# A change to a kernel

A Trainium2 kernel in raw Bass. Each change is traced through the code before it is run; then its result is given, and at the end why.

## The inputs

From the reference program:

~~~python
D_MODEL = 1024
BATCH = 1
SEQ = 1024
DEPTH = 1
MEM_LEN = 256
N_MLSTM_HEADS = 4
MLSTM_HEAD_DIM = 128
MLSTM_WIDTH = N_MLSTM_HEADS * MLSTM_HEAD_DIM
CONV_WIDTH = 4
MLSTM_CHUNK = 128
N_DIFF_HEADS = 4
DIFF_QK_DIM = 64
DIFF_V_DIM = 2 * DIFF_QK_DIM
DIFF_WIDTH = N_DIFF_HEADS * DIFF_V_DIM
Q_BLOCK = 128
N_MEM_HEADS = 4
MEM_HEAD_DIM = 128
MEM_WIDTH = N_MEM_HEADS * MEM_HEAD_DIM
MIX_WIDTH = MLSTM_WIDTH + DIFF_WIDTH + MEM_WIDTH
IN_WIDTHS = (MLSTM_WIDTH, MLSTM_WIDTH, MLSTM_WIDTH,
             2 * N_DIFF_HEADS * DIFF_QK_DIM, 2 * N_DIFF_HEADS * DIFF_QK_DIM, DIFF_WIDTH, DIFF_WIDTH,
             MEM_WIDTH, MEM_WIDTH)
IN_WIDTH = 4608
NORM_EPS = 1e-6
_first_inputs = first_inputs
_narrow_inputs = first_inputs
CHUNK = 64
LEFT_CHUNKS = 8
BAND = (LEFT_CHUNKS + 1) * CHUNK
ATT_HEADS = 8
ATT_HEAD_DIM = 64
ATT_WIDTH = ATT_HEADS * ATT_HEAD_DIM
MAX_REL_DIST = 128
SGU_CHUNK = 128
SGU_GROUPS = 4
SGU_WIDTH = 512
SGU_GROUP_DIM = SGU_WIDTH // SGU_GROUPS
def setup_inputs(seed=0):
    out = dict(first_inputs(seed))
    for name, value in second_inputs(seed + 1).items():
        if name != "x":
            out[name + "_2"] = value
    for name, value in third_inputs(seed + 2).items():
        if name != "x":
            out[name + "_3"] = value
    return out
def setup_inputs(seed=0):
    import zlib
    import numpy as np
    out = dict(_drawn_inputs(seed))
    spreads = {}
    factors = {}
    for name, (base, spread) in spreads.items():
        noise = np.random.default_rng([zlib.crc32(name.encode()), seed]).standard_normal(out[name].shape)
        drawn = base * np.exp(spread * noise) if base else spread * noise
        out[name] = __import__('jax').numpy.asarray(drawn.astype(out[name].dtype))
    for name, factor in factors.items():
        out[name] = (out[name] * factor).astype(out[name].dtype)
    return out
~~~

## The kernel

This version passes the check below. Parts that the changes do not touch are left out, as marked.

~~~python
import math
from contextlib import ExitStack
import concourse.bass as bass
from concourse import mybir
from concourse.alu_op_type import AluOpType as ALU
F32 = mybir.dt.float32
F32R = mybir.dt.float32r
ACT = mybir.ActivationFunctionType
AX = mybir.AxisListType.X
P = 128
D = 1024
KB = D // P
# ... lines 13 to 17 left out
TILES = 16
# ... lines 19 to 29 left out
META = 16
LW = T + META
# ... lines 32 to 89 left out
    at = 0
# ... lines 91 to 101 left out
class Line:
    def __init__(self, eng, sem):
        self.eng, self.sem, self.n = eng, sem, 0
# ... lines 105 to 108 left out
    def wait(self, n=None):
        self.eng.wait_ge(self.sem, self.n if n is None else n)
def wait(eng, sem, n):
    if isinstance(n, int) and n <= 0:
        return
    eng.wait_ge(sem, n)
# ... lines 115 to 117 left out
def build(nc, xT, memT, stream, params, wqkv, sgu, bias2, lru_w, metaT, outT, o_scr, h_scr, blocks=(1, 2, 3)):
    TL, WH = plan(blocks)
    NSLOT = len(TL) // TILES
    with ExitStack() as ctx:
# ... lines 122 to 130 left out
        def L(name, n):
            return S(name), LATER[name][1] + n
        def wait_later(eng, name, n):
            if n > 0:
                eng.wait_ge(*L(name, n))
        def S(name):
            if name in LATER:
                name = LATER[name][0]
            if name not in sems:
                sems[name] = ctx.enter_context(nc.semaphore(name))
            return sems[name]
        base = -(-nc.sbuf_base // 32) * 32
        def at(name, offset, shape, dt=F32):
            return nc.alloc_sbuf_tensor_at(name, shape, dt, offset=base + offset)
        ps = ctx.enter_context(nc.psum_tensor("ps", [P, 8 * BANK], F32))
        RAW = at("raw", 0, [P, 2, TILES, P])
# ... lines 147 to 149 left out
        XHI = at("xhi", X, [P, KB, T], F32R)
        XLO = at("xlo", X + 32768, [P, KB, T], F32R)
        C = X + 66560
        PAR = at("par", C, [P, NPARAM])
        A = C + 8512
# ... lines 155 to 162 left out
        NCOL = small("norm_columns", [P, KB])
# ... lines 164 to 166 left out
        def half(quad, ob):
            c = QUAD * (quad % 2) + 2 * BANK * ob
            return ps[:, c:c + 2 * BANK]
        def free(quad):
            return S(f"quad_free{quad % 2}")
        def freed(quad, ob, loop=None):
# ... lines 173 to 179 stand in the diff
                     diag=at(f"{name}_diag", scr + 12 * n, [P, n]))
            applied = nb if gain else 0
# ... lines 182 to 188 stand in the diff
                norm_counts[step] += k
            return N
        def of(N, step, n):
            return S("norm_" + step), N["before"][step] + n
        def norm_square(act, N, b):
            if b >= 2:
                act.wait_ge(*of(N, "add", b - 1))
            dst = N["acc"][:, :] if b == 0 else N["sq"][:, b % 2, :]
            nc.scalar.activation(dst, N["src"](b), ACT.Square).then_inc(S("norm_sq"), 1)
        def norm_add(dve, N, b):
            if b == 0:
                return
            dve.wait_ge(*of(N, "sq", b + 1))
            if b >= 2:
                dve.wait_ge(*of(N, "add", b - 1))
            nc.vector.tensor_tensor(N["acc"][:, :], N["acc"][:, :], N["sq"][:, b % 2, :], ALU.add)\
# ... lines 205 to 207 left out
        def norm_sum(pe, N):
            norm_columns(pe, N)
            norm_spread(pe, N)
        def norm_columns(pe, N):
            pe.wait_ge(*of(N, "add", N["nb"] - 1))
            for j, w in norm_tiles(N):
                mm = nc.tensor.matmul(ps[0:w, N["bank"] + j:N["bank"] + j + 1], N["acc"][:, P * j:P * j + w],
                                      par("ones", 0, 1), start=True, stop=True)
            mm.then_inc(S("norm_sum"), 1)
        def norm_spread(pe, N):
            pe.wait_ge(*of(N, "diag", 1))
            for c in range(0, N["n"], HALF):
                w, rows = min(HALF, N["n"] - c), min(P, N["n"])
                mm = nc.tensor.matmul(ps[:, N["bank"] + c:N["bank"] + c + w], ONES[0:rows, :], N["diag"][0:rows, c:c + w],
                                      start=True, stop=True)
            mm.then_inc(S("norm_inv"), 1)
        def norm_root(act, N):
            act.wait_ge(*of(N, "sum", 1))
            tiles, rows = len(norm_tiles(N)), min(P, N["n"])
            nc.scalar.activation(NCOL[0:rows, 0:tiles], ps[0:rows, N["bank"]:N["bank"] + tiles], ACT.Sqrt, bias=EPSC[0:rows, :],
                                 scale=1.0 / (N["nb"] * P)).then_inc(S("norm_root"), 1)
        def raw_high(act, N, b):
            nc.scalar.activation(N["hi"](b), N["src"](b), ACT.Copy, scale=N["gain"](b)).then_inc(S("norm_hi"), 1)
        def raw_low(dve, N, b):
            dve.wait_ge(*of(N, "hi", b + 1))
            nc.vector.scalar_tensor_tensor(N["lo"](b), N["src"](b), N["gain"](b), N["hi"](b).bitcast(F32),
                                           ALU.mult, ALU.subtract).then_inc(S("norm_lo"), 1)
        def norm_keep(act, N):
            act.wait_ge(*of(N, "inv", 1))
            nc.scalar.activation(N["kept"][:, :], ps[:, N["bank"]:N["bank"] + N["n"]], ACT.Copy).then_inc(S("norm_kept"), 1)
        def norm_diag(dve, N):
            tiles, rows = len(norm_tiles(N)), min(P, N["n"])
            dve.wait_ge(*of(N, "root", 1))
            nc.vector.reciprocal(NCOL[0:rows, 0:tiles], NCOL[0:rows, 0:tiles]).then_inc(S("norm_recip"), 1)
            dve.wait_ge(*of(N, "recip", 1))
            nc.vector.tensor_tensor(N["diag"][0:rows, :].rearrange("p (j t) -> p j t", j=tiles),
# ... lines 244 to 246 left out
        def norm_inv(dve, N):
            norm_diag(dve, N)
            dve.wait_ge(*of(N, "inv", 1))
            return ps[:, N["bank"]:N["bank"] + N["n"]]
        def norm_apply(dve, N, following=None):
            inv = norm_inv(dve, N)
            for b in range(N["nb"] + 1):
                if b < N["nb"]:
                    dst = N["out"](b) if N["out"] else N["sq"][:, b % 2, :]
                    if not N["out"] and b >= 2:
                        dve.wait_ge(*of(N, "lo", b - 1))
                    nc.vector.scalar_tensor_tensor(dst, N["src"](b), N["gain"](b), inv, ALU.mult, ALU.mult)\
# ... lines 259 to 261 left out
                if b >= 1 and not N["out"]:
                    dve.wait_ge(*of(N, "hi", b))
                    nc.vector.tensor_tensor(N["lo"](b - 1), N["sq"][:, (b - 1) % 2, :], N["hi"](b - 1).bitcast(F32),
                                            ALU.subtract).then_inc(S("norm_lo"), 1)
        def norm_again(dve, N, first, end):
# ... lines 267 to 288 stand in the diff
                nc.scalar.activation(N["hi"](b), N["sq"][:, b % 2, :], ACT.Copy).then_inc(S("norm_hi"), 1)
        def slot_start(pe, slot, loop):
            pe.wait_ge(split_done, up(slot + 1, loop))
        def quad_start(pe, quad, loop=None):
            n = 2 * (quad // 2)
# ... lines 294 to 302 stand in the diff
                q = quad + o // o_per_quad
                if o % o_per_quad == 0:
                    quad_start(pe, q, qloop)
                c0 = QUAD * (q % 2) + 2 * BANK * (o % o_per_quad)
                for n, k in enumerate(ks):
                    if before and (o, n) in before:
                        before[o, n]()
                    s, r = slot + t // TILES, (slot + t // TILES) % 2
                    first = t % TILES == 0
                    if first:
# ... lines 313 to 320 stand in the diff
                            mm = nc.tensor.matmul(ps[:, c0 + c:c0 + c + width], w, x(k, a, width),
                                                  start=(n == 0 and m == 0), stop=(n == len(ks) - 1 and m == 2))
# ... lines 323 to 330 stand in the diff
                if o % o_per_quad == o_per_quad - 1:
                    mm.then_inc(quad_ready, 1)
        def down_tiles(pe, where, n, ready, sloop, qloop):
            slot, quad = where
            order = [(o, k) for o in range(4) for k in range(n - 1)] + [(o, n - 1) for o in range(4)]
            order += [(o, k) for o in range(4, 8) for k in range(n)]
            for o, k in order:
                q = quad + o // 2
                if k == 0 and o % 2 == 0:
                    quad_start(pe, q, qloop)
# ... lines 341 to 343 left out
                first = t % TILES == 0
                if first:
                    slot_start(pe, s, sloop)
                if o == 0:
                    pe.wait_ge(*ready(k))
                w_hi, w_lo = WHI[:, r, t % TILES, :], WLO[:, r, t % TILES, :]
                for m, (w, x) in enumerate(((w_hi, hhi), (w_hi, hlo), (w_lo, hhi))):
                    for a, c in ((0, 0), (HALF, BANK)):
                        mm = nc.tensor.matmul(ps[:, c0 + c:c0 + c + HALF], w, x(k, a, HALF),
                                              start=(k == 0 and m == 0), stop=(k == n - 1 and m == 2))
                        if first:
                            mm.then_inc(slot_used, 1)
                        first = False
                if k == n - 1 and o % 2 == 1:
                    mm.then_inc(quad_ready, 1)
        def token_tiles(pe, where, xhi, xlo, nt=NT):
            slot, quad = where
            for i in range(2):
# ... lines 362 to 364 left out
                first = s > 0
                for tt in range(nt):
# ... lines 367 to 370 left out
                    for kk in range(4):
# ... lines 372 to 374 left out
                        for m, (x, w) in enumerate(((xhi, w_hi), (xhi, w_lo), (xlo, w_hi))):
# ... lines 376 to 379 left out
                            first = False
                    if i == 1 and (tt % 4 == 3 or tt == nt - 1):
                        mm.then_inc(quad_ready, 1)
# ... lines 383 to 400 left out
        def _(pool):
            def split(r, loads, done, used):
                pool.wait_ge(raw_loaded[r], loads)
                if used is not None:
                    pool.wait_ge(slot_used, used)
# ... lines 406 to 423 left out
        if 1 in blocks:
            XS = at("x_in", A, [P, KB, T])
            NRM1 = norm_set("n1", lambda b: XS[:, b, :], T, lambda b: par("norm_g", b), A + 32768, WH["x_m"][1],
                            hi=lambda b: XHI[:, b, :], lo=lambda b: XLO[:, b, :])
            PR = at("pre", A, [P, 12, T])
            XCV = PR[:, 0:4, :]
            QT = at("q_t", A + 16384, [P, H1, T])
            KT = at("k_t", A + 32768, [P, H1, T])
# ... lines 432 to 471 left out
            MXH = at("mem_hi", A + 57344, [P, KB, MEM], F32R)
            MXL = at("mem_lo", A + 65536, [P, KB, MEM], F32R)
            MS = at("mem_in", A + 73728, [P, KB, MEM])
            NRMM = norm_set("nm", lambda b: MS[:, b, :], MEM, lambda b: par("mem_norm_g", b), A + 81920, WH["mem_k"][1],
                            hi=lambda b: MXH[:, b, :], lo=lambda b: MXL[:, b, :])
# ... lines 477 to 503 left out
        def pe_block1(pe):
# ... lines 505 to 511 left out
            for n in range(13):
# ... lines 513 to 523 left out
                if n >= 1:
                    m = n - 1
                    src = KT[:, m % 2, :] if m < 4 else (QT if m < 8 else KT)[:, m % 4, :]
# ... lines 527 to 591 left out
            last = WH["v_d"][1] + 1
# ... lines 593 to 642 left out
            last = WH["q_c"][1] + 1
# ... lines 644 to 673 left out
        def act_block1(act):
# ... lines 675 to 744 left out
            for name, dst, scale in (("q_d", QT, -SCD), ("k_d", KD, 1.0)):
                q0 = WH[name][1]
                for b in range(4):
                    q = q0 + b // 2
                    act.wait_ge(quad_ready, q + 1)
                    nc.scalar.activation(dst[:, b, :], half(q, b % 2), ACT.Copy, scale=scale).then_inc(free(q), 1)
            q0 = WH["v_d"][1]
            for s in range(2):
                act.wait_ge(quad_ready, q0 + s + 1)
                for ob in range(2):
                    nc.scalar.activation(VD[:, 4 * s + 2 * ob:4 * s + 2 * ob + 2, :],
                                         half(q0 + s, ob).rearrange("p (t c) -> p t c", t=2), ACT.Copy).then_inc(free(q0 + s), 1)
# ... lines 757 to 759 left out
            for i in range(n_steps + 3):
# ... lines 761 to 767 left out
                if 1 <= i <= n_steps:
# ... lines 769 to 772 left out
                    nc.scalar.activation(PTD[s % 2][:, 0:n], ps[:, 4 * BANK:4 * BANK + n], ACT.Copy).then_inc(S("d_ptk"), 1)
# ... lines 774 to 793 left out
            for b in range(4):
                q = q0 + b // 2
                act.wait_ge(quad_ready, q + 1)
                nc.scalar.activation(KM[:, b, :], half(q, b % 2)[:, 0:MEM], ACT.Copy).then_inc(free(q), 1)
            q0 = WH["mem_v"][1]
            act.wait_ge(quad_ready, q0 + 1)
            nc.scalar.activation(VM[:, :, :], half(q0, 0).rearrange("p (t c) -> p t c", t=2), ACT.Copy).then_inc(free(q0), 2)
            q0 = WH["q_c"][1]
            for b in range(4):
                q = q0 + b // 2
                act.wait_ge(quad_ready, q + 1)
                nc.scalar.activation(QC[:, b, :], half(q, b % 2), ACT.Copy).then_inc(free(q), 1)
            for j in range(NT + 2):
                if j >= 2:
                    act.wait_ge(S("c_pt"), j - 1)
                    wait(act, S("c_o"), j - 2)
                    nc.scalar.activation(PTC[:, :], ps[:, 4 * BANK:6 * BANK], ACT.Copy).then_inc(S("c_ptk"), 1)
# ... lines 811 to 819 left out
            for zb in range(13):
                if zb < 12:
                    q = q0 + zb // 2
                    act.wait_ge(quad_ready, q + 1)
                    wait(act, S("y_done"), zb)
                    nc.scalar.activation(SIL[:, :], half(q, zb % 2), ACT.Silu).then_inc(free(q), 1)
                if 1 <= zb <= 8:
                    act.wait_ge(S("y_done"), zb)
                    nc.scalar.activation(YH[:, zb - 1, :], PR[:, zb - 1, :], ACT.Copy).then_inc(S("y_hi"), 1)
# ... lines 829 to 831 left out
            for zb in range(8, 12):
                act.wait_ge(S("y_done"), zb + 1)
                nc.scalar.activation(YHC[:, zb - 8, :], PR[:, zb, :], ACT.Copy).then_inc(S("y_hi"), 1)
# ... lines 835 to 839 left out
        def dve_block1(dve):
# ... lines 841 to 845 left out
            dve.wait_ge(quad_ready, WH["x_m"][1] + 1)
# ... lines 847 to 1025 left out
            for zb in range(13):
# ... lines 1027 to 1030 left out
                if 1 <= zb <= 8:
                    dve.wait_ge(S("y_hi"), zb)
                    dve.wait_ge(S("y_done"), zb)
                    nc_v.tensor_tensor(YL[:, zb - 1, :], PR[:, zb - 1, :], YH[:, zb - 1, :].bitcast(F32), ALU.subtract)\
                        .then_inc(S("y_lo"), 1)
            for zb in range(8, 12):
                dve.wait_ge(S("y_hi"), zb + 1)
                nc_v.tensor_tensor(YL[:, zb, :], PR[:, zb, :], YHC[:, zb - 8, :].bitcast(F32), ALU.subtract)\
                    .then_inc(S("y_lo"), 1)
            for b in range(KB):
                q = WH["out_1"][1] + b // 2
                dve.wait_ge(quad_ready, q + 1)
                dve.wait_ge(S(f"x_again{b // 2}"), 16)
                nc_v.tensor_tensor(HX[:, b, :], HX[:, b, :], half(q, b % 2), ALU.add).then_inc(free(q), 1)
                if b >= 1:
                    norm_add(dve, NRMF, b - 1)
            norm_add(dve, NRMF, KB - 1)
            norm_apply(dve, NRMF, NRM2 if 2 in blocks else None)
        HH = at("hidden_hi", A + 49152, [P, 4, T], F32R)
        HL = at("hidden_lo", A + 65536, [P, 4, T], F32R)
        FA = at("ff_act", A + 32768, [P, 2, T])
# ... lines 1052 to 1070 stand in the diff
                eng.wait_ge(S("f3_x"), up(blocks_before + j + 1, loop and (loop[0], 4)))
        def act_group(act, k, n, up_quad, blocks_before, loop, N=None):
# ... lines 1073 to 1108 stand in the diff
                made(dve, k, j, up_quad, blocks_before, loop, first)
                dve.wait_ge(S(k + "_hi"), up(blocks_before + j + 1, bl))
                nc.vector.tensor_tensor(HL[:, j, :], FT[:, j % 2, :], HH[:, j, :].bitcast(F32), ALU.subtract)\
# ... lines 1112 to 1117 stand in the diff
                    norm_add(dve, N, b - 1)
            if N:
                norm_add(dve, N, KB - 1)
        def layer(k):
            b, ff = (2, FF2) if k == "f2" else (3, FF3)
            slots, quads = (6, 8) if k == "f2" else (4, 8)
            return lambda g: (WH[f"up_{b}_{g}"], WH[f"down_{b}_{g}"]), ff // 4, ff % 4, slots, quads
# ... lines 1125 to 1130 stand in the diff
                pe_group(pe, k, rest, *at_group(full), 4 * full, None)
# ... lines 1132 to 1137 stand in the diff
                act_group(act, k, rest, at_group(full)[0][1], 4 * full, None)
        def dve_groups(dve, k, stream_tile, first, N):
            at_group, full, rest, slots, quads = layer(k)
            up_q, down_q = at_group(0)[0][1], at_group(0)[1][1]
            last = full if rest else full - 1
            dve_group(dve, k, 4, up_q, down_q, 0, None, stream_tile, first=first)
            with dve.Fori(1, last) as i:
                dve_group(dve, k, 4, up_q, down_q, 0, (i, slots, quads), stream_tile)
            dve_group(dve, k, rest or 4, at_group(last)[0][1], at_group(last)[1][1], 4 * last, None, stream_tile, N)
        if 2 in blocks:
            NRM2 = norm_set("n2", lambda b: H[:, b, :], T, lambda b: par("norm_mix_2", b), A + 32768, WH["q_2"][1],
                            hi=lambda b: XHI[:, b, :], lo=lambda b: XLO[:, b, :])
# ... lines 1150 to 1173 left out
            NRMG = norm_set("n2g", lambda b: H2[:, b, :], T, lambda b: par("norm_ffn_2", b), A + 32768, WH["up_2_0"][1],
                            hi=lambda b: XHI[:, b, :], lo=lambda b: XLO[:, b, :], spread_at=A + 81920)
# ... lines 1176 to 1184 left out
        def pe_block2(pe):
# ... lines 1186 to 1189 left out
            last = WH["v_2"][1] + 1
# ... lines 1191 to 1233 left out
            for pair in range(2):
                feature_tiles(pe, WH[f"gate_0{pair}"], 4, range(KB), xhi, xlo)
                feature_tiles(pe, WH[f"branch_0{pair}"], 4, range(4), ahi, alo,
                              ready=(lambda n: (S("att_lo"), n + 1)) if pair == 0 else None)
            token_tiles(pe, WH["vs_2"], xhi, xlo)
            feature_tiles(pe, WH["u_2"], 4, range(KB), xhi, xlo)
            last = WH["u_2"][1] + 1
# ... lines 1241 to 1250 left out
            for pair in range(2):
                feature_tiles(pe, WH[f"gate_1{pair}"], 4, range(KB), xhi, xlo)
                feature_tiles(pe, WH[f"branch_1{pair}"], 4, range(4), shi, slo,
                              ready=(lambda n: (S("sgu_lo_done"), n + 1)) if pair == 0 else None)
            feature_tiles(pe, WH["out_2"], 8, range(KB), xhi, xlo, ready=lambda n: (S("mg_lo"), n + 1), last=S("mg_used"))
            pe_groups(pe, "f2", NRMG)
            norm_sum(pe, NRMO)
        def act_block2(act):
# ... lines 1259 to 1263 left out
            for b in range(KB):
                if 1 in blocks:
                    act.wait_ge(*of(NRMF, "x", b + 1))
# ... lines 1267 to 1272 left out
            nc.scalar.activation(BIAS[:, :, :], BIAS[:, :, :], ACT.Copy, scale=-1.0).then_inc(S("bias_turned"), 1)
            act.wait_ge(S("h_spilled"), 16)
            for name, dst, scale in (("q_2", Q2, -(64.0 ** -0.5)), ("k_2", K2, 1.0)):
                q0 = WH[name][1]
                for b in range(4):
                    q = q0 + b // 2
                    act.wait_ge(quad_ready, q + 1)
                    nc.scalar.activation(dst[:, b, :], half(q, b % 2), ACT.Copy, scale=scale).then_inc(free(q), 1)
            q0 = WH["v_2"][1]
            for s in range(2):
                act.wait_ge(quad_ready, q0 + s + 1)
                for ob in range(2):
                    nc.scalar.activation(V2[:, 4 * s + 2 * ob:4 * s + 2 * ob + 2, :],
                                         half(q0 + s, ob).rearrange("p (t c) -> p t c", t=2), ACT.Copy).then_inc(free(q0 + s), 1)
            n_steps = len(STEPS2)
            for i in range(n_steps + 2):
                if i >= 2:
# ... lines 1290 to 1293 left out
                    nc.scalar.activation(PT2[:, s % 3, 0:n], ps[:, 4 * BANK:4 * BANK + n], ACT.Copy).then_inc(S("a_ptk"), 1)
# ... lines 1295 to 1301 left out
            for b in range(4):
                nc.scalar.activation(ATH[:, b, :], AT[:, b, :], ACT.Copy).then_inc(S("att_hi_done"), 1)
            def gates(branch, pair):
                q0 = WH[f"gate_{branch}{pair}"][1]
                for b in range(4):
                    q = q0 + b // 2
                    act.wait_ge(quad_ready, q + 1)
                    if pair:
                        before = WH[f"branch_{branch}0"][1] + b // 2
                        act.wait_ge(free(before), freed(before, b % 2))
# ... lines 1312 to 1321 left out
            for s in range(2):
                act.wait_ge(quad_ready, q0 + s + 1)
                for ob in range(2):
                    nc.scalar.activation(VS[:, 4 * s + 2 * ob:4 * s + 2 * ob + 2, :],
                                         half(q0 + s, ob).rearrange("p (t c) -> p t c", t=2), ACT.Gelu_apprx_tanh)\
# ... lines 1327 to 1330 left out
            for b in range(4):
                q = q0 + b // 2
                act.wait_ge(quad_ready, q + 1)
                nc.scalar.activation(U2[:, b, :], half(q, b % 2), ACT.Gelu_apprx_tanh).then_inc(free(q), 1)
            for g in range(4):
# ... lines 1336 to 1338 left out
                nc.scalar.activation(SH[:, g, :], U2[:, g, :], ACT.Copy).then_inc(S("sgu_hi_done"), 1)
# ... lines 1340 to 1344 left out
            for b in range(KB):
                act.wait_ge(S("merged"), b + 1)
                nc.scalar.activation(XHI[:, b, :], MG[:, b, :], ACT.Copy).then_inc(S("mg_hi"), 1)
            def out_square(b):
                q = WH["out_2"][1] + b // 2
                act.wait_ge(free(q), freed(q, b % 2))
                norm_square(act, NRMG, b)
            def out_high(b):
                if b < KB - 1:
                    act.wait_ge(*L("mg_used", b + 1))
                raw_high(act, NRMG, b)
            for b in range(6):
                out_square(b)
            for b in range(6):
                out_high(b)
            for b in range(6, KB):
                out_square(b)
# ... lines 1362 to 1369 stand in the diff
                q = q0 + b // 2
                act.wait_ge(free(q), freed(q, b % 2))
                norm_square(act, NRMO, b)
            norm_root(act, NRMO)
        def dve_block2(dve):
# ... lines 1375 to 1408 left out
            def merge(branch, pair):
                for b in range(4):
                    q, o = WH[f"branch_{branch}{pair}"][1] + b // 2, 4 * pair + b
                    gate = WH[f"gate_{branch}{pair}"][1] + b // 2
                    dve.wait_ge(quad_ready, q + 1)
                    dve.wait_ge(free(gate), freed(gate, b % 2))
                    if branch == 0:
                        nc.vector.tensor_tensor(MG[:, o, :], SG[:, b, :], half(q, b % 2), ALU.mult).then_inc(free(q), 1)
                    else:
                        wait(dve, S("merged"), o)
                        nc.vector.tensor_tensor(TMG[:, :], SG[:, b, :], half(q, b % 2), ALU.mult).then_inc(free(q), 1)
# ... lines 1420 to 1435 left out
            for tt in range(NT):
                x = VS[:, tt, :]
                nc.vector.tensor_scalar(x, x, MV2[:, tt, 0:1], MV2[:, tt, 1:2], ALU.subtract, ALU.mult).then_inc(S("vn"), 1)
# ... lines 1439 to 1453 left out
            for g in range(4):
                dve.wait_ge(S("sgu_hi_done"), g + 1)
                nc.vector.tensor_tensor(SL[:, g, :], U2[:, g, :], SH[:, g, :].bitcast(F32), ALU.subtract)\
# ... lines 1457 to 1459 left out
            for b in range(KB):
                dve.wait_ge(S("mg_hi"), b + 1)
                nc.vector.tensor_tensor(XLO[:, b, :], MG[:, b, :], XHI[:, b, :].bitcast(F32), ALU.subtract).then_inc(S("mg_lo"), 1)
            dve.wait_ge(S("h2_loaded"), 16)
            for b in range(KB):
                q = WH["out_2"][1] + b // 2
                dve.wait_ge(quad_ready, q + 1)
                nc.vector.tensor_tensor(H2[:, b, :], H2[:, b, :], half(q, b % 2), ALU.add).then_inc(free(q), 1)
                if 1 <= b < 6:
                    norm_add(dve, NRMG, b - 1)
                if b == 5:
                    norm_add(dve, NRMG, 5)
                    for i in range(6):
                        raw_low(dve, NRMG, i)
            norm_add(dve, NRMG, KB - 2)
            raw_low(dve, NRMG, KB - 2)
            norm_add(dve, NRMG, KB - 1)
# ... lines 1477 to 1485 stand in the diff
            H2I = H2 if 2 in blocks else at("h2", A, [P, KB, T])
            MT = at("meta", A + 49152, [P, KB, META])
            XH3 = at("xhi3", X, [P, KB, LW], F32R)
            XL3 = at("xlo3", X + 33280, [P, KB, LW], F32R)
            FIRST3 = WH[PAIRS3[0][0]][1]
            NRM3M = norm_set("n3m", lambda b: MT[:, b, :], META, lambda b: par("norm_mix_g_3", b), A + 49664, FIRST3,
                             hi=lambda b: XH3[:, b, 0:META], lo=lambda b: XL3[:, b, 0:META])
            NRM3 = norm_set("n3", lambda b: H2I[:, b, :], T, lambda b: par("norm_mix_g_3", b), A + 32768, FIRST3,
                            hi=lambda b: XH3[:, b, META:LW], lo=lambda b: XL3[:, b, META:LW])
# ... lines 1495 to 1521 left out
            NRMP = norm_set("n3p", lambda b: H3[:, b, :], T, lambda b: par("norm_mlp_g_3", b), A + 54336, WH["up_3_0"][1],
                            hi=lambda b: XHI[:, b, :], lo=lambda b: XLO[:, b, :], bank=2, spread_at=A + 81920)
# ... lines 1524 to 1536 left out
        def pe_out(pe, name, o, ready=None):
# ... lines 1538 to 1545 left out
            for k in range(KB):
                if ready:
                    pe.wait_ge(*ready(k))
# ... lines 1549 to 1555 left out
            mm.then_inc(quad_ready, 1)
# ... lines 1557 to 1564 left out
        def pe_block3(pe):
            norm_sum(pe, NRM3M)
            norm_sum(pe, NRM3)
            pe.wait_ge(*of(NRM3M, "lo", KB))
# ... lines 1569 to 1589 left out
            last = QUAD3["l", 3]
# ... lines 1591 to 1622 left out
            def lru_half(o, between=None):
                c0 = MINE + 2 * BANK * (o % 2)
                wait_later(pe, "lh_kept", o - 1)
                for k in range(4):
# ... lines 1627 to 1630 left out
                    first = t % TILES == 0
# ... lines 1632 to 1636 left out
                    for m, (w, x) in enumerate(((w_hi, xhi), (w_hi, xlo), (w_lo, xhi))):
                        for a in (0, HALF):
# ... lines 1639 to 1642 left out
                            first = False
# ... lines 1644 to 1674 left out
            feature_tiles(pe, WH["out_3b"], 8, range(4, 8), xhi, xlo, ready=lambda n: L("cc_lo", n + 1), last=S("cc_used"),
                          before={(1, 0): rms_sums, (1, 2): rms_columns, (2, 0): rms_spread, (3, 0): lambda: pe.wait_ge(*L("cc_inv_kept", 1))})
            pe_groups(pe, "f3", NRMP)
            norm_sum(pe, NRME)
        def act_block3(act):
# ... lines 1680 to 1684 left out
            else:
                act.wait_ge(*of(NRMO, "sum", 1))
# ... lines 1687 to 1693 left out
            for b in range(KB):
                if 2 in blocks:
                    act.wait_ge(*of(NRMO, "x", b + 1))
# ... lines 1697 to 1706 left out
            def keep(kind, b, dst, pad, func):
                q = QUAD3[kind, b]
                act.wait_ge(quad_ready, q + 1)
# ... lines 1710 to 1721 left out
            def keep_l(b):
                q = QUAD3["l", b]
                act.wait_ge(S("c_gated"), 4)
                act.wait_ge(quad_ready, q + 1)
# ... lines 1726 to 1806 left out
            for b in range(4):
                act.wait_ge(*L("l_scaled", b + 1))
                nc.scalar.activation(XHI[:, b, :], YLW[:, b, META:LW], ACT.Copy).then_inc(S("l_hi"), 1)
            act.wait_ge(*L("l_lo", 4))
            act.dma_start(HL3[1][:, :, :], h_blocks[:, 4:8, :]).then_inc(S("h3_loaded1"), 16)
            def keep_half(o):
                act.wait_ge(*L("lh_ready", o + 1))
                c0 = MINE + 2 * BANK * (o % 2)
                nc.scalar.activation(HL3[o // 4][:, o % 4, :], ps[:, c0:c0 + T], ACT.Copy).then_inc(S("lh_kept"), 1)
# ... lines 1816 to 1828 left out
            for b in range(4):
                act.wait_ge(*L("cc_moved", 2 * (b + 1)))
                nc.scalar.activation(CCO[:, b, :], CCO[:, b, :], ACT.Silu, bias=par("cc_ln_b_3", b),
                                     scale=par("cc_ln_g_3", b)).then_inc(S("cc_silu"), 1)
                act.wait_ge(S("cc_silu"), b + 1)
                nc.scalar.activation(XHI[:, 4 + b, :], CCO[:, b, :], ACT.Copy, scale=par("out_norm_cc_g_3", b))\
# ... lines 1835 to 1843 left out
            nc.scalar.activation(INVC[:, :], ps[:, OTHER + 2 * BANK:OTHER + 2 * BANK + T], ACT.Copy).then_inc(S("cc_inv_kept"), 1)
            def out_square(b):
                act.wait_ge(*L("h3_done", b + 1))
                norm_square(act, NRMP, b)
            def out_high(b):
                if 4 <= b < KB - 1:
                    act.wait_ge(*L("cc_used", b - 3))
                raw_high(act, NRMP, b)
# ... lines 1852 to 1856 left out
            out_high(4)
            out_high(5)
            out_square(6)
            out_square(7)
            out_high(6)
# ... lines 1862 to 1869 stand in the diff
                q = q0 + b // 2
                act.wait_ge(free(q), freed(q, b % 2))
                norm_square(act, NRME, b)
            norm_root(act, NRME)
        def dve_block3(dve):
# ... lines 1875 to 1883 left out
            dve.wait_ge(*of(NRM3, "lo", KB))
# ... lines 1885 to 1895 left out
            def kept(kind, b):
# ... lines 1897 to 2002 left out
            nc.vector.scalar_tensor_tensor(VCOL[:, :], s2, 1.0 / (4 * P), VCOL[:, :], ALU.mult, ALU.subtract).then_inc(S("cc_var"), 1)
# ... lines 2004 to 2013 left out
            def cc_low(b):
                dve.wait_ge(*L("cc_hi", b + 1))
                nc.vector.scalar_tensor_tensor(XLO[:, 4 + b, :], CCO[:, b, :], par("out_norm_cc_g_3", b),
                                               XHI[:, 4 + b, :].bitcast(F32), ALU.mult, ALU.subtract).then_inc(S("cc_lo"), 1)
# ... lines 2018 to 2031 left out
            for b in range(KB):
                q = WH["out_3b"][1] + b // 2
                dve.wait_ge(quad_ready, q + 1)
                nc.vector.tensor_tensor(H3[:, b, :], half(q, b % 2), INVC[:, :], ALU.mult).then_inc(free(q), 1)
                dve.wait_ge(free(q), freed(q, b % 2))
                nc.vector.tensor_tensor(H3[:, b, :], H3[:, b, :], HL3[b // 4][:, b % 4, :], ALU.add).then_inc(S("h3_done"), 1)
                if 1 <= b < 6:
                    norm_add(dve, NRMP, b - 1)
                if 1 <= b < 5:
                    raw_low(dve, NRMP, b - 1)
                if b == 5:
                    norm_add(dve, NRMP, 5)
                    raw_low(dve, NRMP, 4)
                    raw_low(dve, NRMP, 5)
            norm_add(dve, NRMP, KB - 2)
            norm_add(dve, NRMP, KB - 1)
            raw_low(dve, NRMP, KB - 2)
# ... lines 2049 to 2061 stand in the diff
        def _(pe):
            if 1 in blocks:
                pe_block1(pe)
            if 2 in blocks:
                pe_block2(pe)
            if 3 in blocks:
# ... lines 2068 to 2077 left out
        def _(act):
# ... lines 2079 to 2085 left out
            for b in range(KB):
                act.wait_ge(*of(NRME, "x", b + 1))
# ... lines 2088 to 2101 left out
        at, n = PARAMS[name]
# ... lines 2103 to 2147 left out
~~~

## The check

Each version is built for the chip and then run in the instruction-level simulator with its race detector on. The run must end, and the outputs must be finite and agree with the reference within bounds. A version can fail by a data race, a semaphore race, a deadlock, NaN or inf, wrong values, a read of memory that it has not written, or a refusal by the build. The simulator fills memory that was never written with NaN and refuses most reads of bytes that still belong to an earlier tile.

## Change 1, to the kernel above

~~~diff
--- before.py
+++ after.py
@@ -173,7 +173,7 @@
             return up(2 * (quad // 2) + ob + 1, loop)
         quad_ready, split_done, slot_used, hi_done = S("quad_ready"), S("split_done"), S("slot_used"), S("hi_done")
         raw_loaded = [S("raw_loaded0"), S("raw_loaded1")]
-        norm_counts = dict(sq=0, add=0, sum=0, root=0, recip=0, diag=0, inv=0, x=0, hi=0, lo=0, used=0, kept=0)
+        norm_counts = dict(sq=0, add=0, sum=0, root=0, recip=0, diag=0, inv=0, x=0, hi=0, lo=0, kept=0)
         def norm_set(name, src, n, gain, scr, before, nb=KB, hi=None, lo=None, out=None, bank=0, spread_at=None):
             N = dict(bank=QUAD * ((before + 1) % 2) + BANK * bank, src=src, n=n, gain=gain, nb=nb, hi=hi, lo=lo, out=out, before=dict(norm_counts),
                      sq=at(f"{name}_sq", scr, [P, 2, n]), acc=at(f"{name}_acc", scr + 8 * n, [P, n]),
@@ -182,7 +182,7 @@
             cut = (2 * nb if spread_at else nb) if hi else 0
             if spread_at:
                 N["kept"] = at(f"{name}_spread", spread_at, [P, n])
-                norm_counts["used"] += nb - 1
+                N["again"] = at(f"{name}_again", A + 32768, [P, 2, n])
                 norm_counts["kept"] += 1
             for step, k in (("sq", nb), ("add", nb - 1), ("sum", 1), ("root", 1), ("recip", 1), ("diag", 1),
                             ("inv", 1), ("x", applied), ("hi", cut), ("lo", cut)):
@@ -267,22 +267,19 @@
             for b in range(first, end):
                 if b >= 2:
                     dve.wait_ge(*of(N, "lo", KB + b - 1))
-                nc.vector.scalar_tensor_tensor(N["sq"][:, b % 2, :], N["src"](b), N["gain"](b), N["kept"][:, :],
+                nc.vector.scalar_tensor_tensor(N["again"][:, b % 2, :], N["src"](b), N["gain"](b), N["kept"][:, :],
                                                ALU.mult, ALU.mult).then_inc(S("norm_x"), 1)
                 if b >= 1:
                     norm_low_again(dve, N, b - 1)
         def norm_low_again(dve, N, b):
             dve.wait_ge(*of(N, "hi", KB + b + 1))
-            nc.vector.tensor_tensor(N["lo"](b), N["sq"][:, b % 2, :], N["hi"](b).bitcast(F32), ALU.subtract)\
+            nc.vector.tensor_tensor(N["lo"](b), N["again"][:, b % 2, :], N["hi"](b).bitcast(F32), ALU.subtract)\
                 .then_inc(S("norm_lo"), 1)
         def norm_hi_again(act, N, last_raw):
+            act.wait_ge(quad_ready, last_raw + 1)
             for b in range(KB):
                 act.wait_ge(*of(N, "x", b + 1))
-                if b < KB - 1:
-                    act.wait_ge(*of(N, "used", b + 1))
-                else:
-                    act.wait_ge(quad_ready, last_raw + 1)
-                nc.scalar.activation(N["hi"](b), N["sq"][:, b % 2, :], ACT.Copy).then_inc(S("norm_hi"), 1)
+                nc.scalar.activation(N["hi"](b), N["again"][:, b % 2, :], ACT.Copy).then_inc(S("norm_hi"), 1)
         def norm_hi(act, N):
             for b in range(N["nb"]):
                 act.wait_ge(*of(N, "x", b + 1))
@@ -294,9 +291,7 @@
             if loop is not None or n > 0:
                 pe.wait_ge(free(quad), up(n, loop))
         def feature_tiles(pe, where, outs, ks, xhi, xlo, chunks=((0, HALF, 0), (HALF, HALF, BANK)), ready=None,
-                          qloop=None, sloop=None, o_per_quad=2, before=None, raw=None, last=None):
-            if raw:
-                ready = lambda n: of(raw[0], "lo", n + 1)
+                          qloop=None, sloop=None, o_per_quad=2, before=None, last=None):
             slot, quad = where
             t = 0
             for o in range(outs):
@@ -313,8 +308,6 @@
                         slot_start(pe, s, sloop)
                     if ready and o == 0:
                         pe.wait_ge(*ready(n))
-                    if raw and o == raw[1]:
-                        pe.wait_ge(*of(raw[0], "lo", KB + n + 1))
                     w_hi, w_lo = WHI[:, r, t % TILES, :], WLO[:, r, t % TILES, :]
                     for m, (w, x) in enumerate(((w_hi, xhi), (w_hi, xlo), (w_lo, xhi))):
                         for a, width, c in chunks:
@@ -323,8 +316,6 @@
                             if first and (s > 0 or sloop is not None):
                                 mm.then_inc(slot_used, 1)
                             first = False
-                    if raw and o == raw[1] - 1 and n < KB - 1:
-                        mm.then_inc(S("norm_used"), 1)
                     if last and o == outs - 1 and n < len(ks) - 1:
                         mm.then_inc(last, 1)
                     t += 1
@@ -1052,19 +1043,18 @@
         FT = at("ff_tmp", A + 40960, [P, 2, T])
         hhi = lambda k, a, w: HH[:, k, a:a + w]
         hlo = lambda k, a, w: HL[:, k, a:a + w]
-        RAW_OUTS = 2
         def pe_group(pe, k, n, up_where, down_where, blocks_before, loop, N=None):
             sl = loop and (loop[0], loop[1])
             ql = loop and (loop[0], loop[2])
             outs = 2 * n if k == "f2" else n
-            before = N and {(0, 5 if k == "f2" else 6): lambda: norm_columns(pe, N), (1, 2): lambda: norm_spread(pe, N)}
+            before = N and {(0, 7): lambda: norm_columns(pe, N), (1, 2): lambda: norm_spread(pe, N)}
             feature_tiles(pe, up_where, outs, range(KB), xhi, xlo, sloop=sl, qloop=ql, o_per_quad=outs // n,
-                          before=before, raw=N and (N, RAW_OUTS))
+                          before=before, ready=N and (lambda m: of(N, "lo", m + 1)))
             bl = loop and (loop[0], n)
             down_tiles(pe, down_where, n, lambda m: (S(k + "_lo"), up(blocks_before + m + 1, bl)), sl, ql)
         def made(eng, k, j, up_quad, blocks_before, loop, N):
-            if k == "f2" and N and j == 0:
-                eng.wait_ge(*L("ff_x", 1))
+            if k == "f2" and N:
+                eng.wait_ge(*L("ff_x", j + 1))
             elif k == "f2":
                 eng.wait_ge(free(up_quad + j), freed(up_quad + j, 1, loop and (loop[0], loop[2])))
             else:
@@ -1073,36 +1063,41 @@
             ql, bl = loop and (loop[0], loop[2]), loop and (loop[0], n)
             for j in range(n):
                 q = up_quad + j
-                if N and k == "f2" and j == 0:
+                if N and k == "f2":
                     act.wait_ge(free(q), freed(q, 0))
-                    nc.scalar.activation(FA[:, 0, :], FA[:, 0, :], ACT.Silu).then_inc(S("ff_raw"), 1)
-                elif not N or k == "f2" or j >= RAW_OUTS:
+                    nc.scalar.activation(FA[:, j % 2, :], FA[:, j % 2, :], ACT.Silu).then_inc(S("ff_raw"), 1)
+                elif not N:
                     act.wait_ge(quad_ready, up(q + 1, ql))
                     nc.scalar.activation(FA[:, j % 2, :], half(q, 0), ACT.Silu if k == "f2" else ACT.Relu)\
                         .then_inc(free(q), 1 if k == "f2" else 2)
                 made(act, k, j, up_quad, blocks_before, loop, N)
                 nc.scalar.activation(HH[:, j, :], FT[:, j % 2, :], ACT.Copy).then_inc(S(k + "_hi"), 1)
+            if N:
+                norm_hi_again(act, N, up_quad + n - 1)
         def relu_raw(dve, N, j, q):
             dve.wait_ge(quad_ready, q + 1)
             nc.vector.scalar_tensor_tensor(FA[:, j % 2, :], half(q, 0), 0.0, N["kept"][:, :], ALU.max, ALU.mult)\
                 .then_inc(free(q), 2)
+        AGAIN = {0: (0, 4), 2: (4, 5), 4: (5, KB)}
         def dve_group(dve, k, n, up_quad, down_quad, blocks_before, loop, stream_tile, N=None, first=None):
             ql, bl = loop and (loop[0], loop[2]), loop and (loop[0], n)
             for j in range(n):
                 q = up_quad + j
                 if j >= 2:
                     dve.wait_ge(S(k + "_lo"), up(blocks_before + j - 1, bl))
-                if k == "f2" and first and j == 0:
+                if k == "f2" and first:
                     dve.wait_ge(quad_ready, q + 1)
-                    nc.vector.tensor_tensor(FA[:, 0, :], half(q, 0), first["kept"][:, :], ALU.mult).then_inc(free(q), 1)
-                    nc.vector.tensor_tensor(FT[:, 0, :], half(q, 1), first["kept"][:, :], ALU.mult).then_inc(free(q), 1)
-                    dve.wait_ge(*L("ff_raw", 1))
+                    nc.vector.tensor_tensor(FA[:, j % 2, :], half(q, 0), first["kept"][:, :], ALU.mult).then_inc(free(q), 1)
+                    nc.vector.tensor_tensor(FT[:, j % 2, :], half(q, 1), first["kept"][:, :], ALU.mult).then_inc(free(q), 1)
+                    dve.wait_ge(*L("ff_raw", j + 1))
                     dve.wait_ge(free(q), freed(q, 1))
-                    nc.vector.tensor_tensor(FT[:, 0, :], FA[:, 0, :], FT[:, 0, :], ALU.mult).then_inc(S("ff_x"), 1)
+                    nc.vector.tensor_tensor(FT[:, j % 2, :], FA[:, j % 2, :], FT[:, j % 2, :], ALU.mult).then_inc(S("ff_x"), 1)
                 elif k == "f2":
                     dve.wait_ge(free(q), freed(q, 0, ql))
                     nc.vector.tensor_tensor(FT[:, j % 2, :], FA[:, j % 2, :], half(q, 1), ALU.mult).then_inc(free(q), 1)
                 else:
+                    if first:
+                        relu_raw(dve, first, j, q)
                     dve.wait_ge(free(q), freed(q, 1, ql))
                     nc.vector.tensor_tensor(FT[:, j % 2, :], FA[:, j % 2, :], FA[:, j % 2, :], ALU.mult)\
                         .then_inc(S(k + "_x"), 1)
@@ -1112,6 +1107,10 @@
                     .then_inc(S(k + "_lo"), 1)
             for b in range(KB):
                 q = down_quad + b // 2
+                if first and b in AGAIN:
+                    norm_again(dve, first, *AGAIN[b])
+                if first and b == 5:
+                    norm_low_again(dve, first, KB - 1)
                 dve.wait_ge(quad_ready, up(q + 1, ql))
                 nc.vector.tensor_tensor(stream_tile[:, b, :], stream_tile[:, b, :], half(q, b % 2), ALU.add).then_inc(free(q), 1)
                 if N and b >= 1:
@@ -1125,6 +1124,7 @@
         def pe_groups(pe, k, N):
             at_group, full, rest, slots, quads = layer(k)
             pe_group(pe, k, 4, *at_group(0), 0, None, N)
+            pe.wait_ge(*of(N, "lo", 2 * KB))
             with pe.Fori(1, full) as i:
                 pe_group(pe, k, 4, *at_group(0), 0, (i, slots, quads))
             if rest:
@@ -1132,6 +1132,7 @@
         def act_groups(act, k, N):
             at_group, full, rest, slots, quads = layer(k)
             act_group(act, k, 4, at_group(0)[0][1], 0, None, N)
+            act.wait_ge(*of(N, "lo", 2 * KB))
             with act.Fori(1, full) as i:
                 act_group(act, k, 4, at_group(0)[0][1], 0, (i, slots, quads))
             if rest:
@@ -1362,8 +1363,6 @@
                 out_high(b)
             norm_root(act, NRMG)
             norm_keep(act, NRMG)
-            norm_hi_again(act, NRMG, WH["up_2_0"][1])
-            act.wait_ge(*of(NRMG, "lo", 2 * KB))
             act_groups(act, "f2", NRMG)
             q0 = WH[f"down_2_{(FF2 - 1) // 4}"][1]
             for b in range(KB):
@@ -1477,9 +1476,6 @@
             raw_low(dve, NRMG, KB - 1)
             norm_diag(dve, NRMG)
             dve.wait_ge(*of(NRMG, "kept", 1))
-            norm_again(dve, NRMG, 0, KB)
-            norm_low_again(dve, NRMG, KB - 1)
-            dve.wait_ge(*of(NRMG, "lo", 2 * KB))
             dve_groups(dve, "f2", H2, NRMG, NRMO)
             norm_apply(dve, NRMO)
         if 3 in blocks:
@@ -1862,8 +1858,6 @@
             out_high(7)
             norm_root(act, NRMP)
             norm_keep(act, NRMP)
-            norm_hi_again(act, NRMP, WH["up_3_0"][1] + RAW_OUTS - 1)
-            act.wait_ge(*of(NRMP, "lo", 2 * KB))
             act_groups(act, "f3", NRMP)
             q0 = WH[f"down_3_{FF3 // 4 - 1}"][1]
             for b in range(KB):
@@ -2049,13 +2043,6 @@
             raw_low(dve, NRMP, KB - 1)
             norm_diag(dve, NRMP)
             dve.wait_ge(*of(NRMP, "kept", 1))
-            up_q = WH["up_3_0"][1]
-            relu_raw(dve, NRMP, 0, up_q)
-            norm_again(dve, NRMP, 0, 5)
-            relu_raw(dve, NRMP, 1, up_q + 1)
-            norm_again(dve, NRMP, 5, KB)
-            norm_low_again(dve, NRMP, KB - 1)
-            dve.wait_ge(*of(NRMP, "lo", 2 * KB))
             dve_groups(dve, "f3", H3, NRMP, NRME)
             norm_apply(dve, NRME)
         @block.tensor
~~~

### Trace

1. The diff, hunk by hunk.
- `norm_counts` loses `used`.
- `norm_set` gains `N["again"]` at A + 32768, `[P, 2, n]`, when `spread_at` is given (NRMG, NRMP).
- `norm_again`, `norm_low_again` and `norm_hi_again` use `again` instead of `sq`. `norm_hi_again` waits once on `quad_ready` and no longer on `used`.
- `feature_tiles` loses `raw`: the `ready` it made, the wait `lo, KB + n + 1` at `o == raw[1]`, and the `norm_used` increment.
- `pe_group` moves `norm_columns` to (0, 7), keeps `norm_spread` at (1, 2), and passes `ready`.
- `made`, `act_group` and `dve_group` give all four j of the first group the raw path (`ff_raw`, `ff_x`, FA, FT, `relu_raw`).
- The down loop gains `AGAIN` calls.
- `pe_groups` and `act_groups` gain a wait on lo 2·KB before the Fori.
- The blocks in act and dve of blocks 2 and 3 that ran the normalised pass early are removed.

2. Space of `again`. With n = T = 1024 it takes 8192 bytes, A + 32768 to A + 40960, exactly FA's bytes. For NRMG these are also the bytes of `sq`. Is FA still in use when DVE writes x 0? The call sits at b = 0 of the down loop, after j = 3. The last FA product feeds `ff_x` or `f3_x`; act's HH copy waits on that, and DVE waits on `k + "_hi"` before its HL subtraction. FA is therefore read out. In the other direction, act writes FA again in group 1 only after `act.wait_ge(*of(N, "lo", 2 * KB))`, which follows the last read of `again`. This closes.

3. The residual stream. `norm_again` reads `src(b)`, the tile that the loop adds into. At b = 0, x 0..3 are made before any add; at b = 2, x 4, before add 4; at b = 4, x 5..7, before add 5. Low 3 comes at b = 2, low 4..6 at b = 4, low 7 at b = 5. The wait `KB + b - 1` for b = 4 asks for lo 0..2 of the second pass, which were issued at b = 0. Values and slots agree.

4. Overwriting XHI and XLO. Act waits for `quad_ready` at `up_quad + n - 1 + 1`, the end of all four up quads (outs 8 at two a quad for f2, 4 at one a quad for f3). DVE's lo waits on hi. Group 1 on PE waits lo 2·KB. Raw operands are no longer read when overwritten, and normalised ones are complete when read.

5. First f2 group, j by j. DVE writes FA[0] and FT[0], each incrementing free(q). Act waits `freed(q, 0)`, does Silu, and increments `ff_raw` to 1. DVE waits for that and for `freed(q, 1)`, multiplies, and increments `ff_x`. At j = 2 DVE first waits for `f2_lo` of j = 0, so FT[0] is free. At j = 3 the counts reach 4. `LATER`, which holds the base of `ff_raw` and `ff_x`, is left out, so whether another name shares those semaphores later cannot be settled here.

6. Deadlock around columns. At (0, 7) PE has waited for lo 1..7, which need raw_high 0..6; act issues those before `norm_root`. `norm_columns` waits for add 7, which needs squares only. Lo 8 needs hi 8, also before `norm_root`. No cycle appears.

7. Waits that went with the removed block in `feature_tiles`. The removed lines were:
`if raw and o == raw[1]: pe.wait_ge(*of(raw[0], "lo", KB + n + 1))`.
With `RAW_OUTS = 2` this stopped PE at o = 2, k = 0 until the first normalised lo block, which came after `kept` was written. What else did that wait protect? The PSUM of the norm.

8. Banks for f2. NRMG has `bank=QUAD * ((before + 1) % 2)` with before = q0 = WH["up_2_0"][1] and `bank=0`. So `norm_spread`, with n = 1024, writes the first two banks of the quad of parity q0 + 1. `norm_keep` on act reads that same range: `ps[:, N["bank"]:N["bank"] + N["n"]]`.
In the up product o = 0 and 1 use quad q0. At o = 2, q = q0 + 1 and `c0 = QUAD * (q % 2) + 2 * BANK * 0`: the same two banks. Its first two matmuls, one a bank, have start=True and overwrite them.

9. Does anything now order act's read before that matmul?
- `quad_start` waits `free(quad)` at 2·((q0 + 1) // 2), met by the frees of quad q0 − 1, the last quad of out_2. `norm_keep` increments `norm_kept`, not a free semaphore.
- The frees of q0 + 1 by DVE come after `kept`, but they are the next occupant's concern.
- `slot_start` at t = 16 waits `split_done` of the weight slot. The printed head of the pool's split waits on loads and `slot_used`; its body is left out, but nothing printed ties it to `norm_kept`.
- `ready` is checked only at o == 0 and concerns raw lo, which precedes the spread result.
- `before` has only (0, 7) and (1, 2). At (1, 2) PE waits for `diag`, which orders act's `norm_root` read, not `norm_keep`.
- DVE waits for `kept` before touching quad q0, but PE waits on no such DVE result before o = 2; the first that would hold it is quad_start of q0 + 2 at o = 4.
So the write and the read are unordered. On the clock, 36 matmuls of o = 1 lie between the spread and o = 2, so act's read probably finishes first, but no semaphore says so. The Trainium skill's PSUM page states that two engines on one bank and quadrant need a semaphore, as the hardware does not arbitrate.

10. The same question for f3. NRMP has bank=2, and up_3 puts one out per quad, so o = 1 uses banks 0 and 1 of quad q0 + 1 while the norm holds banks 2 and 3. o = 2 waits for free(q0), which `relu_raw` gives after `kept`. The down product reaches banks 2 and 3 after later frees. This one closes.

11. Weighing. The arithmetic and buffer sharing hold, and no hang is seen. The f2 overwrite of the spread banks lost its only order and exists on every schedule; likely timing leaves the values right, so the race detector is expected to report it first, as act's PSUM read against PE's write.

Verdict before the run: it fails with a data race (chance of passing: 7 in 100).

### Result

The version failed with a data race.

~~~text
PsumBankConflict: PSUM bank conflict (core 0): PE WRITE(ps) and the earlier Activation READ(ps) both use PSUM bank 0, partitions 0-31, and nothing orders them: the earlier instruction is Activation instruction #562 and engine PE is only synchronized with Activation instructions through #561.
Prior Instruction I-15974 : ACT Activation wait:S[norm_inv]>=5 out=[dt.float32@n2g_spread_289_set:[[1024, 128], [1, 1024]]] in=[dt.float32@ps_set:[[4096, 128], [1, 1024]], 0, 1, 0] func=ActivationFunctionType.Copy  update:S[norm_kept]++1
Current Instruction I-7711 :  PE Matmult wait:S[split_done]>=56 out=[dt.float32@ps_set:[[4096, 128], [1, 512]]] in=[dt.float32r@xhi_52_set:[[8192, 128], [1, 512]], dt.float32r@whi_50_set+2048:[[4096, 128], [1, 128]]] start_tensor_calc=True stop_tensor_calc=False tile_size=(128, 128) tile_position=(0, 0)  update:S[slot_used]++1
~~~

## Trying a fix

Steps 8 and 9 name this fault. Activation #562, waiting `norm_inv` and updating `norm_kept`, is `norm_keep`; the PE matmul with `start_tensor_calc=True` writes bank 0. PE is synchronized only through #561. PE must wait for NRMG's `kept` before o = 2, its first write there.

~~~diff
--- before.py
+++ after.py
@@ -1048,5 +1048,6 @@
             ql = loop and (loop[0], loop[2])
             outs = 2 * n if k == "f2" else n
-            before = N and {(0, 7): lambda: norm_columns(pe, N), (1, 2): lambda: norm_spread(pe, N)}
+            before = N and {(0, 7): lambda: norm_columns(pe, N), (1, 2): lambda: norm_spread(pe, N),
+                            (2, 0): lambda: pe.wait_ge(*of(N, "kept", 1))}
             feature_tiles(pe, up_where, outs, range(KB), xhi, xlo, sloop=sl, qloop=ql, o_per_quad=outs // n,
                           before=before, ready=N and (lambda m: of(N, "lo", m + 1)))
~~~

The wait precedes the first matmul of o = 2 and covers both banks that `norm_keep` reads. No cycle arises: that read needs `norm_inv`, which PE raises from (1, 2). For f3 the same wait is redundant but satisfiable. `norm_kept` is raised once per set and `of` gives its base. The main remaining risk is the left-out `LATER` table, where `ff_raw` and `ff_x` now count to four. A pass is likely. Chance of passing: 85 in 100.

The patched version passed the check.

The run confirms that this wait was the only missing order that the simulator finds; the patched version was not run on a chip. It cures the fault: PE waits on the read's own increment. For f3 it adds order already there. In the cause, "its first write there" is false: `norm_columns` and `norm_spread` write there earlier. In the forecast, "once per set" holds only for sets with `spread_at`.

## Why change 1 failed

The deciding rule, from the PSUM page of the Trainium skill, is that two engines on one bank and quadrant must be ordered. Before the change `pe.wait_ge(*of(raw[0], "lo", KB + n + 1))` protected the banks, since DVE made that lo after `kept`. On a chip. The fault is exposed too, with `PSUM_COLLISION` or wrong data, if the two meet; the matmuls of o = 1 between make that unlikely; not run.

The trace in hindsight. The forecast was right. Steps 8 and 9 decided it and hold, and the count of 36 in step 9 holds too: six k, three products, two chunks.

One phrase of step 6 is too narrow: add 7 does not need "squares only", since on DVE it stands behind earlier `raw_low` calls (for NRMG up to `raw_low(dve, NRMG, KB - 2)`), which wait on a hi. Activation issues those before `norm_root`, so the step's conclusion stands.

Step 5 left `LATER` open and step 9 left the pool's split body open. The failing PE instruction waits on `split_done` and is still unordered, so the split gave no order. The patched version keeps the `ff_raw` and `ff_x` lines of the change and passed in the simulator. Step 9's "act's read probably finishes first" is a guess on timing; not run.

To carry over. When a wait on data is removed because its operands no longer need it, list which PSUM reads by another engine it also ordered, and check the next matmul into those banks for a semaphore that follows the read.
